# A change to a kernel

A Trainium2 kernel in raw Bass. Each change is traced through the code before it is run; then its result is given, and at the end why.

## The inputs

From the reference program:

~~~python
D_MODEL = 1024
BATCH = 1
SEQ = 512
DEPTH = 1
DA_HEADS = 8
DA_HEAD_DIM = 64
DA_V_DIM = 2 * DA_HEAD_DIM
DA_QK_WIDTH = DA_HEADS * 2 * DA_HEAD_DIM
DA_V_WIDTH = DA_HEADS * DA_V_DIM
DA_Q_BLOCK = 128
SSD_D_INNER = 2 * D_MODEL
SSD_HEAD_DIM = 64
SSD_HEADS = SSD_D_INNER // SSD_HEAD_DIM
SSD_GROUPS = 4
SSD_HEADS_PER_GROUP = SSD_HEADS // SSD_GROUPS
SSD_D_STATE = 128
SSD_BC_WIDTH = SSD_GROUPS * SSD_D_STATE
SSD_XBC_WIDTH = SSD_D_INNER + 2 * SSD_BC_WIDTH
SSD_CONV = 4
SSD_CHUNK = 256
DT_MIN = 0.001
DT_MAX = 0.1
N_BRANCHES = 2
IN_SPLITS = (DA_QK_WIDTH, DA_QK_WIDTH, DA_V_WIDTH, SSD_D_INNER, SSD_XBC_WIDTH, SSD_HEADS, N_BRANCHES * D_MODEL)
IN_WIDTH = sum(IN_SPLITS)
PEER_N_KEYS = 128
PEER_N_EXPERTS = PEER_N_KEYS * PEER_N_KEYS
PEER_HEADS = 8
PEER_TOPK = 16
PEER_QUERY_DIM = 256
PEER_HALF_DIM = PEER_QUERY_DIM // 2
PEER_TOKEN_BLOCK = 512
ALPHA = (2 * DEPTH) ** 0.25
BETA = (8 * DEPTH) ** -0.25
EPS = 1e-5
DEPTH_2 = 2
CHUNK = 64
N_MIXERS = 2
NEG = -1e30
def setup_inputs(seed=0):
    out = dict(first_inputs(seed))
    for name, value in second_inputs(seed + 1).items():
        if name != "x":
            out[name + "_2"] = value
    return out
def setup_inputs(seed=0):
    import zlib
    import numpy as np
    out = dict(_drawn_inputs(seed))
    spreads = {}
    factors = {'b_ada': 5.397,
     'conv_b': 8.0,
     'd_skip': 8.0,
     'ssd_norm_w': 6.539,
     'lambda_q1': 5.484,
     'lambda_k1': 8.0,
     'lambda_q2': 8.0,
     'lambda_k2': 8.0,
     'da_subln_w': 7.525,
     'rw_w2_2': 8.0,
     'rw_a0_2': 8.0,
     'rw_k_k_2': 8.0,
     'rw_k_a_2': 8.0,
     'rw_gn_w_2': 8.0,
     'rw_gn_b_2': 23.952,
     'ml_conv_b_2': 8.0,
     'ml_b_i_2': 64.0,
     'ml_hn_w_2': 8.0}
    for name, (base, spread) in spreads.items():
        noise = np.random.default_rng([zlib.crc32(name.encode()), seed]).standard_normal(out[name].shape)
        drawn = base * np.exp(spread * noise) if base else spread * noise
        out[name] = jnp.asarray(drawn.astype(out[name].dtype))
    for name, factor in factors.items():
        out[name] = (out[name] * factor).astype(out[name].dtype)
    return out
~~~

## The kernel

This version passes the check below. Parts that the changes do not touch are left out, as marked.

~~~python
from contextlib import ExitStack
import numpy as np
import concourse.bass as bass
from concourse import mybir
ALU = mybir.AluOpType
ACT = mybir.ActivationFunctionType
AX_X = mybir.AxisListType.X
F32 = mybir.dt.float32
F32R = mybir.dt.float32r
I32 = mybir.dt.int32
U32 = mybir.dt.uint32
P = 128
S = 512
# ... lines 14 to 57 left out
    def sb(self, name, shape, dt=F32):
        return self.ctx.enter_context(self.nc.sbuf_tensor(f"{self.name}_{name}", shape, dt))
# ... lines 60 to 86 left out
        last = nc.tensor.matmul(out, w[:, k], x[:, k], start=(k == 0), stop=(k == n - 1))
# ... lines 88 to 92 left out
        last = nc.tensor.matmul(out, w[1][:, k], x[0][:, k], start=False, stop=(k == n - 1))
# ... lines 94 to 101 left out
        act_s, silu_done, stepped, summed, biased, piece_scaled, piece_added, masked = (ph.sem(n) for n in (
            "act", "silu_done", "stepped", "summed", "biased", "piece_scaled", "piece_added", "masked"))
# ... lines 104 to 234 left out
HALF = ADA_CHUNK // 2
# ... lines 236 to 248 left out
        last = nc.tensor.matmul(out[:, n:n + 1], part[:, n * P:(n + 1) * P], C.ones[:, 0:1], start=True, stop=True)
# ... lines 250 to 260 left out
    at = 48 * layer
# ... lines 262 to 277 left out
        at = slice(tb * P, (tb + 1) * P)
# ... lines 279 to 290 left out
        self.order = order
        self.index = {(name, j): n for n, (name, j, _) in enumerate(order)}
        self.who = {(name, j): w for name, j, w in order}
        self.place, counts = {}, {}
# ... lines 295 to 312 left out
    first = sum(counts[:i])
    return list(range(first, first + counts[i]))
def branch_rounds():
    order = [("dt", 0, "v")]
    def add(n, *steps):
        order.extend((name, n, who) for name, who in steps)
    for i in range(BR_SLOTS + 1):
        p, cur = i - 1, i < BR_SLOTS
# ... lines 321 to 373 left out
    R = Rounds(branch_rounds())
# ... lines 375 to 391 left out
        chain_s = ph.sem("chain")
# ... lines 393 to 410 left out
        mx, nb, sums, rec = (ph.sb(n, [P, 8]) for n in ("mx", "nb", "sums", "rec"))
# ... lines 412 to 415 left out
        bank = ph.ps("bank", [P, BANKS, S])
        gacc = ph.ps("gacc", [P, S])
        flat = C.H[:].rearrange("p a n -> p (a n)")
        ea, at = flat[:, 0:20 * P], flat[:, 20 * P:30 * P]
        t0, t1, dt, cum, one = (yo[0:32, 0], yo[0:32, 1], yo[0:32, 2], yo[0:32, 3], sqb[0:32])
        def of(name, n):
            return bank[:, R.index[name, n] % BANKS]
# ... lines 423 to 498 left out
                def result(name, n):
                    pe.wait_ge(kept_s if R.who[name, n] == "s" else kept_v, R.place[name, n])
# ... lines 501 to 670 left out
                def keep(name, n, dst, func=ACT.Copy, part=slice(None), **kw):
                    act.wait_ge(rounds, R.index[name, n] + 1)
                    nc.scalar.activation(dst, of(name, n)[:, part], func, **kw).then_inc(kept_s, 1)
# ... lines 674 to 829 left out
                def read(name, n):
                    dve.wait_ge(rounds, R.index[name, n] + 1)
                    return of(name, n)
                def kept(ins, name, n):
                    ins.then_inc(kept_v, 1)
                    dve.wait_ge(kept_v, R.place[name, n])
# ... lines 836 to 891 left out
                def output_inverse(p):
                    dve.wait_ge(kept_s, R.place["os", p])
                    nc.vector.reciprocal(small[:, 1], small[:, 0]).then_inc(o_inv, 1)
# ... lines 895 to 975 left out
    for sb in range(TB):
        last = nc.vector.tensor_scalar(e[:, cb_slice(sb)], rows[:, sb * P:S], col(sb), 0.0, ALU.subtract, ALU.min)
# ... lines 978 to 982 left out
def mix_phase(nc, io, C, late):
    W = MIX_TILES
    T = len(W)
    BANKS, SLOTS, STAGE, RING, PARTS, LAG = 5, 2, 4, 3, 4, 3
# ... lines 987 to 1012 left out
        bank = ph.ps("bank", [P, BANKS, S])
# ... lines 1014 to 1018 left out
        def of(kind, i):
            return bank[:, number(kind, i) % BANKS]
# ... lines 1021 to 1219 left out
        x_high, x_low, w_high, w_low, projected, kept, squared, added, summed = (ph.sem(n) for n in (
            "x_high", "x_low", "w_high", "w_low", "projected", "kept", "squared", "added", "summed"))
# ... lines 1222 to 1224 left out
        sq, total = ph.sb("sq", [P, 2, S]), ph.sb("total", [P, S])
# ... lines 1226 to 1307 left out
HEADS_PEER, TOPK = 8, 16
# ... lines 1309 to 1320 left out
SCORE_TILES = 144
GATE_BLOCK = 32
GROUP = 4
# ... lines 1324 to 1330 left out
FIRST_DOTS, HEAD_DOTS, LAST_DOTS = 8, 12, 4
# ... lines 1332 to 1338 left out
    first = FIRST_DOTS + HEAD_DOTS * (i - 2)
# ... lines 1340 to 1375 left out
def peer_phase(nc, io, C):
    SLOTS, BANKS, LOADS = 4, 2, 3
# ... lines 1378 to 1383 left out
    GATE_CUT = BLOCKS // GATE_PARTS
# ... lines 1385 to 1402 left out
        chain_s, tabled = ph.sem("chain"), ph.sem("tabled")
# ... lines 1404 to 1418 left out
        index = ph.sb("index", [P, TB, 2, TOPK], U32)
# ... lines 1420 to 1422 left out
        place = ph.sb("place", [P, 3, TB, TOPK], U32)
# ... lines 1424 to 1428 left out
        first, second = ph.sb("first", [P, 2 * GROUP, P]), ph.sb("second", [P, 2 * GROUP, P])
# ... lines 1430 to 1440 left out
        sq = words[:, 0:4 * S].rearrange("p (r n) -> p r n", n=S)
# ... lines 1442 to 2030 left out
CHUNK = 64
CHUNKS = S // CHUNK
# ... lines 2033 to 2036 left out
DOWN_PARTS = [(0, 8), (8, 8), (16, 6)]
FF_UNITS = UP_TILES + len(DOWN_PARTS) * KT
def swiglu_phase(nc, io, C, layer):
    with Phase(nc, f"ff{layer}") as ph:
        BANKS, SLOTS = 4, 2
# ... lines 2042 to 2058 left out
        row, sq, total, tmp = prod[:, 0], act_sb, prod[:, 0], C.H
# ... lines 2060 to 2279 left out
def rwkv_project_phase(nc, io, C, rkv, wl, al, gl, gl2):
    TILES, SLOTS, BANKS, STAGE, RING = 24, 2, 4, 4, 12
# ... lines 2282 to 2286 left out
    with Phase(nc, "rwproj") as ph:
# ... lines 2288 to 2290 left out
        (small_loaded, diff_s, small_mixed, small_done, mixed, x_high, x_low, freed, w_high, w_low, projected, kept) = (
            ph.sem(n) for n in ("small_loaded", "diff", "small_mixed", "small_done", "mixed", "x_high", "x_low", "freed",
                                "w_high", "w_low", "projected", "kept"))
# ... lines 2294 to 2310 left out
        with ph.block() as block:
# ... lines 2312 to 2436 left out
            def _(act):
# ... lines 2438 to 2468 left out
                for t in range(TILES):
# ... lines 2470 to 2476 left out
                    nc.scalar.activation(rkv[:, t], acc[:, t % BANKS], ACT.Copy).then_inc(kept, 1)
                    if m == 1 and n < 2:
                        for k in range(RING - KT):
                            high(KT * (n + 1) + k)
# ... lines 2481 to 2521 stand in the diff
    for name, j, _ in order:
        size = 2 if name in RW_PAIRED else 1
# ... lines 2524 to 2526 left out
        first[name, j] = at
# ... lines 2528 to 2532 left out
def rwkv_heads_phase(nc, io, C, rkv, wl, al, gl, gl2):
    R = Rounds(rwkv_order())
    FIRST, OWNERS = rwkv_banks(R.order)
    HALVES = (slice(0, 64), slice(64, 128))
# ... lines 2537 to 2546 stand in the diff
        T = {n: ph.sb(n, [P, 2, S]) for n in ("sgw", "a", "sq", "cum", "ce", "dc", "kk", "k2", "ka", "bt", "bon", "AT",
                                              "akt", "x", "y", "q", "bhm", "khm", "vtm", "ht")}
        SAME = {"kt": "sgw", "arb": "a", "rt": "cum", "at": "ce", "kh": "dc", "ark": "kk", "atm": "k2", "bh": "ka",
                "ft": "AT", "m1": "akt", "st": "akt", "p": "x", "qm": "q"}
# ... lines 2551 to 2564 stand in the diff
        def buf(name, j):
            return T[name][:, j % 2]
        def chunked(x):
            return x.rearrange("p (c t) -> p c t", t=CHUNK)
        def halves(x):
            return x.rearrange("p (r n) -> p r n", r=2)
        def blocks(x):
            return x.rearrange("p (r m t) -> p r m t", r=2, t=CHUNK)
        def by_parity(x):
            return x.rearrange("p (m b t) -> p b m t", b=2, t=CHUNK)
        def rows_of(name, h, c):
            return c % 2 if name in BY_TIME or name in BY_TIME_TURNED else h
        def columns_of(name, h, c):
# ... lines 2578 to 2583 left out
            else:
                at = c * CHUNK
# ... lines 2586 to 2593 stand in the diff
            return rkv[:, 8 + j]
        def v_of(j):
            return rkv[:, 16 + j]
        def of(name, j):
            at = FIRST[name, j]
            return bank[:, at:at + 2, 0:HALF] if name in RW_PAIRED else bank[:, at]
        def like(name, x):
            return halves(x) if name in RW_PAIRED else x
        def blocks_of(x):
            return x.rearrange("p r (m t) -> p r m t", t=CHUNK)
        def wide(m):
            return m.unsqueeze(1).broadcast_to([P, CHUNKS, CHUNK])
        def wide_blocks(m):
            return m.unsqueeze(1).unsqueeze(1).broadcast_to([P, 2, CHUNKS // 2, CHUNK])
        with ph.block() as block:
# ... lines 2609 to 2615 left out
            def _(pe):
                issued = iter(R.order)
                def result(name, j):
                    pe.wait_ge(kept_s if R.who[name, j] == "s" else kept_v, R.place[name, j])
                def begin(name, j):
# ... lines 2621 to 2624 left out
                def paired(first, rows, out_half, c):
                    at = (c // 2) * CHUNK
                    return bank[HALVES[out_half], first + rows, at:at + CHUNK]
                def product_of(name, j, left, right):
# ... lines 2629 to 2641 left out
                def turn_heads(name, j, src):
# ... lines 2643 to 2648 left out
                def lora(name, j):
# ... lines 2650 to 2657 left out
                def head_sums(name, j, src):
# ... lines 2659 to 2663 left out
                def block_sums(name, j, src):
                    nc.tensor.matmul(bank[:, begin(name, j)], C.ones_bd[:], src, start=True, stop=True).then_inc(rounds, 1)
                def inputs_of_state(j, c):
                    for h in range(2):
                        out = gy[HALVES[h], c % 2, 0:CHUNK]
                        nc.tensor.matmul(out, piece("bhm", j, h, c), piece("qm", j, h, c), start=True, stop=False)
                        last = nc.tensor.matmul(out, piece("khm", j, h, c), piece("vtm", j, h, c), start=False,
                                                stop=(c == 0))
                    last.then_inc(g_ready if c == 0 else given, 1)
                def chain(j, c):
# ... lines 2674 to 2680 stand in the diff
                    if c == 1:
                        result("ft", j)
                    pe.wait_ge(states, 7 * j + c)
                    pe.wait_ge(given, 6 * j + c)
                    for h in range(2):
                        last = nc.tensor.matmul(gy[HALVES[h], c % 2, 0:CHUNK], piece("ft", j, h, c),
                                                piece("st", j, h, c), start=False, stop=True)
                    last.then_inc(chained, 1)
# ... lines 2689 to 2720 stand in the diff
                    result(f"x{n}", i)
                    out = bank[:, begin(f"y{n}", i)]
# ... lines 2723 to 2726 left out
                def grow(i, n):
                    result(f"q{n}", i)
# ... lines 2729 to 2835 stand in the diff
                    act.wait_ge(rounds, R.index[name, j] + 1)
                    src = of(name, j) if part is None else of(name, j)[:, part]
                    nc.scalar.activation(like(name, dst), src, func, **kw).then_inc(kept_s, 1)
                def square_keys(j):
                    nc.scalar.activation(buf("sq", j), k_of(j), ACT.Square, scale=C.v("k_k", j)).then_inc(squared, 1)
                def decay_rate(j):
                    keep("lw", j, buf("sgw", j), ACT.Sigmoid, bias=C.v("w0", j))
                def in_rate(j):
                    keep("la", j, buf("a", j), ACT.Sigmoid, bias=C.v("a0", j))
                def gates(j):
                    if j >= 3:
                        act.wait_ge(pair_done, j - 2)
                    keep("lg", j, gate[:, j % 3])
                def key_norms(j):
# ... lines 2850 to 2856 stand in the diff
                    cum = buf("cum", j)
# ... lines 2858 to 2866 stand in the diff
                def output_spread(j):
                    keep("va", j, norm[:, 1, j % 2], ACT.Sqrt, part=slice(0, 8), scale=1.0 / CHUNK, bias=eps[:])
                def expand(made, j, which, dst, done):
                    act.wait_ge(made, j + 1)
                    nc.scalar.activation(dst.rearrange("p (n d) -> p n d", d=CHUNK),
                                         inv[:, which, j % 2].unsqueeze(2).broadcast_to([P, 8, CHUNK]), ACT.Copy
# ... lines 2873 to 2932 stand in the diff
                    pool.wait_ge(kept_v, R.place["at", i])
# ... lines 2934 to 2940 stand in the diff
                link = Chain(dve, chain_s)
                tt = nc.vector.tensor_tensor
                stt = nc.vector.scalar_tensor_tensor
                def read(name, j):
                    dve.wait_ge(rounds, R.index[name, j] + 1)
                    return of(name, j)
                def kept(ins, name, j):
                    ins.then_inc(kept_v, 1)
                    dve.wait_ge(kept_v, R.place[name, j])
                def masked(name, j, dst, mask):
                    kept(tt(blocks(buf(dst, j)), blocks_of(read(name, j)), wide_blocks(mask), ALU.mult), name, j)
                def first_inverse(j):
# ... lines 2953 to 2955 left out
                def grown(name, j):
                    x = by_parity(buf("x", j))
                    kept(tt(x, x, blocks_of(read(name, j)), ALU.add), name, j)
                def decays_of(j):
                    dve.wait_ge(kept_s, R.place["lw", j])
                    link(nc.vector.tensor_tensor_scan(buf("cum", j), C.carry[:], buf("sgw", j), 0.0, ALU.mult, ALU.add))
                    link(tt(buf("ce", j), buf("cum", j), buf("sgw", j), ALU.subtract))
                    cum = chunked(buf("cum", j))
                    tt(chunked(buf("dc", j)), cum[:, :, CHUNK - 1:CHUNK].broadcast_to([P, CHUNKS, CHUNK]), cum,
                       ALU.subtract).then_inc(decays, 1)
                def key_inverse(j):
# ... lines 2967 to 2969 left out
                def weighted_keys(j):
                    dve.wait_ge(kept_s, R.place["la", j])
                    link(nc.vector.tensor_scalar(buf("k2", j), buf("a", j), -1.0, C.v("k_a", j), ALU.add, ALU.mult))
                    link(stt(out=buf("k2", j), in0=buf("k2", j), scalar=1.0, in1=k_of(j), op0=ALU.add, op1=ALU.mult))
# ... lines 2974 to 2979 stand in the diff
                    stt(out=buf("at", j), in0=buf("kk", j), scalar=-1.0, in1=buf("ce", j), op0=ALU.mult, op1=ALU.mult)
                    tt(buf("bt", j), buf("ka", j), buf("sgw", j), ALU.mult).then_inc(at_bt, 1)
                def bonus_factors(j):
                    stt(out=buf("sq", j), in0=r_of(j), scalar=C.v("r_k", j), in1=buf("k2", j), op0=ALU.mult,
                        op1=ALU.mult).then_inc(rk_made, 1)
                def reading_factors(j):
                    dve.wait_ge(exps, 5 * j + 5)
                    tt(buf("rt", j), r_of(j), buf("cum", j), ALU.mult).then_inc(rt_made, 1)
                def key_factors(j):
                    tt(buf("kt", j), buf("k2", j), buf("sgw", j), ALU.mult).then_inc(kt_made, 1)
                def end_factors(j):
                    tt(buf("bh", j), buf("ka", j), buf("dc", j), ALU.mult)
                    tt(buf("kh", j), buf("k2", j), buf("dc", j), ALU.mult).then_inc(bh_kh, 1)
                def first_state(j):
                    dve.wait_ge(g_ready, j + 1)
                    nc.vector.tensor_copy(buf("st", j)[:, CHUNK:2 * CHUNK], gy[:, 0, 0:CHUNK]).then_inc(states, 1)
                def next_state(j, c):
                    dve.wait_ge(chained, 6 * j + c)
# ... lines 2998 to 3004 stand in the diff
                def output_inverse(j):
                    dve.wait_ge(kept_s, R.place["va", j])
                    nc.vector.reciprocal(inv[:, 1, j % 2], norm[:, 1, j % 2]).then_inc(inv_v, 1)
                def output(j):
# ... lines 3009 to 3017 left out
                link(nc.vector.memset(lower64[:], 0.0))
# ... lines 3019 to 3087 stand in the diff
    tiles = []
    for i in range(ML_PAIRS):
        tiles += [("q", i), ("k", i), ("v", 2 * i), ("v", 2 * i + 1), ("g", 2 * i), ("g", 2 * i + 1)]
    return tiles + [("y", t) for t in range(KT)]
def mlstm_rounds():
    order = [("nf", 0, "v"), ("gi", 0, "s"), ("gf", 0, "s")]
    def add(n, *steps):
        order.extend((name, n, who) for name, who in steps)
    for i in range(ML_PAIRS + 1):
        p, cur = i - 1, i < ML_PAIRS
# ... lines 3098 to 3134 left out
def mlstm_phase(nc, io, C):
    R = Rounds(mlstm_rounds())
    W = mlstm_tiles()
    BANKS, SLOTS = 8, 2
    PAIRS, LAST = ML_PAIRS, ML_PAIRS - 1
# ... lines 3140 to 3150 left out
        chain_s = ph.sem("chain")
# ... lines 3152 to 3161 left out
        num, sq, frow = (ph.sb(n, [P, 2, S]) for n in ("num", "sq", "frow"))
# ... lines 3163 to 3169 left out
        bank = ph.ps("bank", [P, BANKS, S])
# ... lines 3171 to 3173 left out
        def of(name, n):
            return bank[:, R.index[name, n] % BANKS]
# ... lines 3176 to 3178 left out
        def buf(h):
            return h % 4
# ... lines 3181 to 3211 left out
                def result(name, n):
                    pe.wait_ge(kept_s if R.who[name, n] == "s" else kept_v, R.place[name, n])
# ... lines 3214 to 3361 left out
                def keep(name, n, dst, func=ACT.Copy):
                    act.wait_ge(rounds, R.index[name, n] + 1)
                    nc.scalar.activation(dst, of(name, n), func).then_inc(kept_s, 1)
# ... lines 3365 to 3658 left out
        def sb(name, shape):
            return ctx.enter_context(nc.sbuf_tensor(name, shape, F32))
# ... lines 3661 to 3671 left out
        def sb(name, shape, dt=F32):
            return ctx.enter_context(nc.sbuf_tensor(name, shape, dt))
# ... lines 3674 to 3678 left out
        self.keep, self.keep64, self.strict = sb("keep", [P, P]), sb("keep64", [P, 64]), sb("strict", [P, P])
        self.level = sb("level", [P, 6, P])
# ... lines 3681 to 3697 left out
        C = Consts(nc, ctx)
# ... lines 3699 to 3781 left out
~~~

## The check

Each version is built for the chip and then run in the instruction-level simulator with its race detector on. The run must end, and the outputs must be finite and agree with the reference within bounds. A version can fail by a data race, a semaphore race, a deadlock, NaN or inf, wrong values, a read of memory that it has not written, or a refusal by the build. The simulator fills memory that was never written with NaN and refuses most reads of bytes that still belong to an earlier tile. The race detector takes semaphore waits and drains, with what follows from them, as order. Queue order serves between TensorE's matmuls and transposes, except in the row-tile case below; on another engine it does not order a compute instruction's write after an earlier compute instruction's read, whatever the distance. It also counts as data races, when nothing orders them, two engines on one PSUM bank and 32-partition quadrant, reads included; two matmuls from different row tiles of one tiling mode into one bank and quadrant; and two Pool instructions in which different Q7 cores both read or both write the same 16 partitions, the cores being counted from each operand's start partition. A wait on an engine's compute instruction covers its earlier compute instructions. Most reads of SBUF or PSUM bytes last written under another tensor's name are refused, padding included.

## Change 1, to the kernel above

~~~diff
--- before.py
+++ after.py
@@ -2481,41 +2481,45 @@
 RW_PAIRS = KT
 RW_BANKS = 6
 RW_PAIRED = {"at", "x0", "akt", "x1", "x2", "x3", "x4", "x5", "q1", "q2", "q3", "q4", "q5", "m1", "arb", "ark", "p", "qm",
-             "ht", "ft"}
+             "ht", "ft", "yw"}
+def rwkv_rounds():
+    for i in range(-1, RW_PAIRS + 2):
+        yield i, *(0 <= j < RW_PAIRS for j in (i + 1, i, i - 1, i - 2))
 def rwkv_order():
     order = []
     def add(j, *steps):
-        order.extend((name, j, who) for name, who in steps)
-    add(0, ("lw", "s"), ("la", "s"), ("lg", "s"), ("nk", "s"), ("nb", "v"))
-    for i in range(RW_PAIRS):
-        prv, nxt = i > 0, i + 1 < RW_PAIRS
-        add(i, ("at", "v"), ("x0", "v"), ("akt", "v"), ("bhm", "s"), ("khm", "s"), ("bo", "v"), ("q1", "s"), ("y0", "s"),
-            ("vtm", "s"), ("atm", "s"), ("x1", "v"), ("m1", "s"), ("q2", "s"), ("y1", "s"))
-        if nxt:
-            add(i + 1, ("lw", "s"))
-        add(i, ("x2", "v"))
-        add(i, ("q3", "s"), ("y2", "s"))
-        if nxt:
-            add(i + 1, ("lg", "s"))
+        if 0 <= j < RW_PAIRS:
+            order.extend((name, j, who) for name, who in steps)
+    for i, *_ in rwkv_rounds():
+        n, p, o = i + 1, i - 1, i - 2
+        add(i, ("at", "v"))
+        add(p, ("x4", "v"))
+        add(n, ("nk", "s"))
+        add(i, ("x0", "v"))
+        add(n, ("lw", "s"))
+        add(p, ("q5", "s"))
+        add(o, ("vb", "v"))
+        add(p, ("y4", "s"))
+        add(n, ("lg", "s"))
+        add(p, ("x5", "v"))
+        add(i, ("y0", "s"))
+        add(p, ("y5", "s"))
+        add(i, ("q1", "s"), ("akt", "v"))
+        add(p, ("p", "s"), ("qm", "s"))
+        add(i, ("x1", "v"))
+        add(p, ("ft", "s"), ("ht", "v"), ("yw", "s"))
+        add(i, ("q2", "s"), ("y1", "s"))
+        add(n, ("la", "s"))
+        add(i, ("bhm", "s"), ("arb", "v"), ("x2", "v"))
+        add(n, ("nb", "v"))
+        add(i, ("ark", "v"), ("atm", "s"), ("y2", "s"), ("q3", "s"))
+        add(p, ("yb", "v"))
+        add(i, ("m1", "s"))
+        add(n, ("vtm", "s"))
         add(i, ("x3", "v"))
-        if nxt:
-            add(i + 1, ("la", "s"))
-        add(i, ("q4", "s"), ("y3", "s"), ("x4", "v"))
-        if prv:
-            add(i - 1, ("mu", "v"))
-        add(i, ("arb", "v"), ("q5", "s"), ("y4", "s"))
-        if nxt:
-            add(i + 1, ("nk", "s"))
-        if prv:
-            add(i - 1, ("va", "s"))
-        add(i, ("x5", "v"), ("ark", "v"), ("y5", "s"))
-        if nxt:
-            add(i + 1, ("nb", "v"))
-        add(i, ("p", "s"), ("qm", "s"))
-        if prv:
-            add(i - 1, ("vb", "v"))
-        add(i, ("ht", "v"), ("ft", "s"))
-    add(RW_PAIRS - 1, ("mu", "v"), ("va", "s"), ("vb", "v"))
+        add(p, ("mu", "v"))
+        add(i, ("q4", "s"), ("khm", "s"), ("y3", "s"), ("bo", "v"))
+        add(p, ("va", "s"))
     return order
 def rwkv_banks(order):
     first, owners, last, at = {}, {}, {}, 0
@@ -2537,10 +2541,10 @@
     HALF = S // 2
     with Phase(nc, "rw") as ph:
         names = ("out_loaded", "masks", "rounds", "kept_s", "kept_v", "squared", "exps", "decays", "inv_k", "at_bt",
-                 "kt_made", "bh_kh", "rt_made", "rk_made", "levels", "g_ready", "given", "y_within", "states", "chained", "y_ready",
-                 "y_kept", "squares", "inv_v", "rows_k", "rows_v", "pair_done")
+                 "kt_made", "bh_kh", "rt_made", "rk_made", "levels", "g_ready", "given", "states", "chained",
+                 "squares", "inv_v", "rows_k", "rows_v", "pair_done")
         (out_loaded, masks, rounds, kept_s, kept_v, squared, exps, decays, inv_k, at_bt, kt_made, bh_kh, rt_made,
-         rk_made, levels, g_ready, given, y_within, states, chained, y_ready, y_kept, squares, inv_v, rows_k, rows_v, pair_done) = (
+         rk_made, levels, g_ready, given, states, chained, squares, inv_v, rows_k, rows_v, pair_done) = (
             ph.sem(n) for n in names)
         chain_s = ph.sem("chain")
         w2, a2, g2, g2b = lora_weights(C)
@@ -2551,14 +2555,13 @@
         T.update({n: T[m] for n, m in SAME.items()})
         gate = ph.sb("gate", [P, 3, S])
         lev = ph.sb("lev", [P, 2, S])
-        wc = ph.sb("wc", [P, 2, CHUNKS])
+        wc = ph.sb("wc", [P, 3, CHUNKS])
         norm, inv = ph.sb("norm", [P, 2, 2, 8]), ph.sb("inv", [P, 2, 2, 8])
         eps = ph.sb("eps", [P, 1])
         strict64, ident64 = ph.sb("strict64", [P, CHUNK]), ph.sb("ident64", [P, CHUNK])
         level64, lower64 = ph.sb("level64", [P, 6, CHUNK]), ph.sb("lower64", [P, CHUNK])
         bank = ph.ps("bank", [P, RW_BANKS, S])
         gy = ph.ps("gy", [P, 2, S])
-        ybank = gy[:, :, HALF:S]
         BY_TIME = {"AT", "akt", "arb", "ark", "p", "qm"}
         BY_TIME_TURNED = {"x", "bhm", "khm", "vtm"}
         BY_HEAD_PARITY = {"q", "m1", "ht", "ft"}
@@ -2586,8 +2589,8 @@
             return slice(at, at + CHUNK)
         def piece(name, j, h, c):
             return T[name][HALVES[rows_of(name, h, c)], j % 2, columns_of(name, h, c)]
-        def level_piece(n, h, c):
-            return lev[HALVES[c % 2], n % 2, columns_of("AT", h, c)]
+        def level_piece(i, n, h, c):
+            return lev[HALVES[c % 2], (5 * i + n) % 2, columns_of("AT", h, c)]
         def r_of(j):
             return rkv[:, j]
         def k_of(j):
@@ -2674,7 +2677,7 @@
                     if c == 0:
                         result("qm", j)
                         if j:
-                            pe.wait_ge(y_kept, j)
+                            pe.wait_ge(states, 7 * j)
                         inputs_of_state(j, 0)
                         inputs_of_state(j, 1)
                         return
@@ -2689,32 +2692,32 @@
                     if c < CHUNKS - 2:
                         inputs_of_state(j, c + 1)
                 def outputs_within(j):
+                    result("qm", j)
                     result("ark", j)
-                    pe.wait_ge(states, 7 * j + 7)
+                    first = begin("yw", j)
                     for c in range(CHUNKS):
-                        at = (c // 2) * CHUNK
                         for h in range(2):
-                            out = ybank[HALVES[h], c % 2, at:at + CHUNK]
-                            nc.tensor.matmul(out, piece("qm", j, h, c), piece("arb", j, h, c), start=(c < 2), stop=False)
+                            out = paired(first, c % 2, h, c)
+                            nc.tensor.matmul(out, piece("qm", j, h, c), piece("arb", j, h, c), start=True, stop=False)
                             last = nc.tensor.matmul(out, piece("vtm", j, h, c), piece("ark", j, h, c), start=False,
-                                                    stop=False)
-                    last.then_inc(y_within, 1)
+                                                    stop=True)
+                    last.then_inc(rounds, 1)
                 def outputs_before(j):
                     result("ht", j)
-                    pe.wait_ge(y_within, j + 1)
+                    pe.wait_ge(states, 7 * j + 7)
+                    out = bank[:, begin("yb", j)]
                     for c in range(1, CHUNKS):
-                        at = (c // 2) * CHUNK
                         for h in range(2):
-                            last = nc.tensor.matmul(ybank[HALVES[h], c % 2, at:at + CHUNK], piece("st", j, h, c),
-                                                    piece("ht", j, h, c), start=False, stop=(c >= CHUNKS - 2))
-                    last.then_inc(y_ready, 1)
+                            last = nc.tensor.matmul(out[HALVES[h], c * CHUNK:(c + 1) * CHUNK], piece("st", j, h, c),
+                                                    piece("ht", j, h, c), start=True, stop=True)
+                    last.then_inc(rounds, 1)
                 def level(i, n):
                     result(f"x{n - 1}", i)
                     pe.wait_ge(levels, 5 * i + n)
                     first = begin(f"q{n}", i)
                     for c in range(CHUNKS):
                         for h in range(2):
-                            last = nc.tensor.matmul(paired(first, c % 2, h, c), level_piece(n, h, c), piece("x", i, h, c),
+                            last = nc.tensor.matmul(paired(first, c % 2, h, c), level_piece(i, n, h, c), piece("x", i, h, c),
                                                     start=True, stop=True)
                     last.then_inc(rounds, 1)
                 def turned(i, n):
@@ -2729,107 +2732,110 @@
                     result(f"y{n - 1}", i)
                     product_of(f"x{n}", i, "y", "q")
                 pe.wait_ge(masks, 1)
-                for name in ("lw", "la", "lg"):
-                    lora(name, 0)
-                pe.wait_ge(squared, 1)
-                head_sums("nk", 0, buf("sq", 0))
-                pe.wait_ge(rows_k, 1)
-                turn("nb", 0, buf("ka", 0))
-                for i in range(RW_PAIRS):
-                    prv, nxt = i > 0, i + 1 < RW_PAIRS
-                    pe.wait_ge(at_bt, i + 1)
-                    product_of("at", i, "bt", "at")
-                    product_of("x0", i, "at", "bt")
+                for i, nxt, cur, prv, old in rwkv_rounds():
+                    if cur:
+                        pe.wait_ge(at_bt, i + 1)
+                        product_of("at", i, "bt", "at")
                     if prv:
-                        chain(i - 1, 1)
-                    pe.wait_ge(kt_made, i + 1)
-                    product_of("akt", i, "kt", "at")
-                    pe.wait_ge(bh_kh, i + 1)
-                    turn("bhm", i, buf("bh", i))
-                    turn("khm", i, buf("kh", i))
-                    if prv:
-                        chain(i - 1, 2)
-                    pe.wait_ge(rk_made, i + 1)
-                    block_sums("bo", i, buf("sq", i))
-                    level(i, 1)
-                    turned(i, 0)
-                    if prv:
-                        chain(i - 1, 3)
-                    turn("vtm", i, v_of(i))
-                    turn_heads("atm", i, buf("at", i))
-                    grow(i, 1)
-                    if prv:
-                        chain(i - 1, 4)
-                    result("akt", i)
-                    result("vtm", i)
-                    product_of("m1", i, "akt", "vtm")
-                    level(i, 2)
-                    turned(i, 1)
-                    if prv:
-                        chain(i - 1, 5)
-                    if nxt:
-                        lora("lw", i + 1)
-                    grow(i, 2)
-                    if prv:
-                        chain(i - 1, 6)
-                    level(i, 3)
-                    turned(i, 2)
-                    if nxt:
-                        lora("lg", i + 1)
-                    grow(i, 3)
-                    if prv:
-                        outputs_within(i - 1)
-                    if nxt:
-                        lora("la", i + 1)
-                    level(i, 4)
-                    turned(i, 3)
-                    if prv:
-                        outputs_before(i - 1)
-                    grow(i, 4)
-                    if prv:
-                        pe.wait_ge(y_kept, i)
-                        block_sums("mu", i - 1, buf("y", i - 1))
-                    pe.wait_ge(rt_made, i + 1)
-                    product_of("arb", i, "bt", "rt")
-                    level(i, 5)
-                    turned(i, 4)
+                        grow(i - 1, 4)
                     if nxt:
                         pe.wait_ge(squared, i + 2)
                         head_sums("nk", i + 1, buf("sq", i + 1))
+                    if cur:
+                        product_of("x0", i, "at", "bt")
+                    if nxt:
+                        lora("lw", i + 1)
+                    if prv:
+                        level(i - 1, 5)
+                    if old:
+                        pe.wait_ge(rows_v, i - 1)
+                        turn("vb", i - 2, buf("bhm", i - 2))
+                    if prv:
+                        turned(i - 1, 4)
+                    if nxt:
+                        lora("lg", i + 1)
+                    if prv:
+                        grow(i - 1, 5)
+                    if cur:
+                        turned(i, 0)
+                    if prv:
+                        turned(i - 1, 5)
+                    if cur:
+                        level(i, 1)
+                        pe.wait_ge(kt_made, i + 1)
+                        product_of("akt", i, "kt", "at")
+                    if prv:
+                        result("y5", i - 1)
+                        result("atm", i - 1)
+                        product_of("p", i - 1, "y", "atm")
+                        result("m1", i - 1)
+                        product_of("qm", i - 1, "y", "m1")
+                    if cur:
+                        grow(i, 1)
+                    if prv:
+                        result("p", i - 1)
+                        result("bhm", i - 1)
+                        product_of("ft", i - 1, "p", "bhm")
+                        chain(i - 1, 0)
+                        result("arb", i - 1)
+                        product_of("ht", i - 1, "p", "arb")
+                        outputs_within(i - 1)
+                        chain(i - 1, 1)
+                    if cur:
+                        level(i, 2)
+                        turned(i, 1)
+                    if nxt:
+                        lora("la", i + 1)
+                    if cur:
+                        pe.wait_ge(bh_kh, i + 1)
+                        turn("bhm", i, buf("bh", i))
+                    if prv:
+                        chain(i - 1, 2)
+                    if cur:
+                        pe.wait_ge(rt_made, i + 1)
+                        product_of("arb", i, "bt", "rt")
+                    if prv:
+                        chain(i - 1, 3)
+                    if cur:
+                        grow(i, 2)
+                    if prv:
+                        chain(i - 1, 4)
+                    if nxt:
+                        pe.wait_ge(rows_k, i + 2)
+                        turn("nb", i + 1, buf("ka", i + 1))
+                    if cur:
+                        product_of("ark", i, "kt", "rt")
+                    if prv:
+                        chain(i - 1, 5)
+                    if cur:
+                        turn_heads("atm", i, buf("at", i))
+                    if prv:
+                        chain(i - 1, 6)
+                    if cur:
+                        turned(i, 2)
+                        level(i, 3)
+                    if prv:
+                        outputs_before(i - 1)
+                    if cur:
+                        result("akt", i)
+                        result("vtm", i)
+                        product_of("m1", i, "akt", "vtm")
+                    if nxt:
+                        turn("vtm", i + 1, v_of(i + 1))
+                    if cur:
+                        grow(i, 3)
+                    if prv:
+                        result("yb", i - 1)
+                        block_sums("mu", i - 1, buf("y", i - 1))
+                    if cur:
+                        level(i, 4)
+                        turn("khm", i, buf("kh", i))
+                        turned(i, 3)
+                        pe.wait_ge(rk_made, i + 1)
+                        block_sums("bo", i, buf("sq", i))
                     if prv:
                         pe.wait_ge(squares, i)
                         head_sums("va", i - 1, buf("x", i - 1))
-                    grow(i, 5)
-                    product_of("ark", i, "kt", "rt")
-                    turned(i, 5)
-                    if nxt:
-                        pe.wait_ge(rows_k, i + 2)
-                        turn("nb", i + 1, buf("ka", i + 1))
-                    result("y5", i)
-                    result("atm", i)
-                    product_of("p", i, "y", "atm")
-                    result("m1", i)
-                    product_of("qm", i, "y", "m1")
-                    if prv:
-                        pe.wait_ge(rows_v, i)
-                        turn("vb", i - 1, buf("bhm", i - 1))
-                    result("p", i)
-                    result("arb", i)
-                    product_of("ht", i, "p", "arb")
-                    result("bhm", i)
-                    product_of("ft", i, "p", "bhm")
-                    chain(i, 0)
-                last_pair = RW_PAIRS - 1
-                for c in range(1, CHUNKS - 1):
-                    chain(last_pair, c)
-                outputs_within(last_pair)
-                outputs_before(last_pair)
-                pe.wait_ge(y_kept, RW_PAIRS)
-                block_sums("mu", last_pair, buf("y", last_pair))
-                pe.wait_ge(squares, RW_PAIRS)
-                head_sums("va", last_pair, buf("x", last_pair))
-                pe.wait_ge(rows_v, RW_PAIRS)
-                turn("vb", last_pair, buf("bhm", last_pair))
             @block.scalar
             def _(act):
                 def keep(name, j, dst, func=ACT.Copy, part=None, **kw):
@@ -2850,7 +2856,7 @@
                     keep("nk", j, norm[:, 0, j % 2], ACT.Sqrt, part=slice(0, 8))
                 def decay_exps(j):
                     act.wait_ge(decays, j + 1)
-                    for dst, src in ((wc[:, j % 2], chunked(buf("cum", j))[:, :, CHUNK - 1]), (buf("ce", j), buf("ce", j)),
+                    for dst, src in ((wc[:, j % 3], chunked(buf("cum", j))[:, :, CHUNK - 1]), (buf("ce", j), buf("ce", j)),
                                      (buf("dc", j), buf("dc", j))):
                         nc.scalar.activation(dst, src, ACT.Exp, scale=DECAY).then_inc(exps, 1)
                 def total_exps(j):
@@ -2858,9 +2864,13 @@
                     nc.scalar.activation(buf("sgw", j), cum, ACT.Exp, scale=-DECAY).then_inc(exps, 1)
                     act.wait_ge(exps, 5 * j + 4)
                     nc.scalar.activation(cum, cum, ACT.Exp, scale=DECAY).then_inc(exps, 1)
-                def keep_output(j):
-                    act.wait_ge(y_ready, j + 1)
-                    nc.scalar.activation(by_parity(buf("y", j)), blocks_of(ybank), ACT.Copy).then_inc(y_kept, 1)
+                def first_turned(j):
+                    if j >= 2:
+                        act.wait_ge(pair_done, j - 1)
+                    keep("y0", j, buf("y", j))
+                def keep_within(j):
+                    act.wait_ge(rounds, R.index["yw", j] + 1)
+                    nc.scalar.activation(by_parity(buf("y", j)), blocks_of(of("yw", j)), ACT.Copy).then_inc(kept_s, 1)
                 def square_outputs(j):
                     act.wait_ge(kept_v, R.place["mu", j])
                     nc.scalar.activation(buf("x", j), buf("y", j), ACT.Square).then_inc(squares, 1)
@@ -2873,60 +2883,59 @@
                                          ).then_inc(done, 1)
                 act.wait_ge(masks, 1)
                 square_keys(0)
-                decay_rate(0)
-                in_rate(0)
-                gates(0)
-                key_norms(0)
-                expand(inv_k, 0, 0, buf("ka", 0), rows_k)
-                decay_exps(0)
-                total_exps(0)
-                for i in range(RW_PAIRS):
-                    prv, nxt = i > 0, i + 1 < RW_PAIRS
-                    keep("bhm", i, buf("bhm", i))
-                    keep("khm", i, buf("khm", i))
-                    keep("q1", i, buf("q", i))
-                    keep("y0", i, buf("y", i))
-                    keep("vtm", i, buf("vtm", i))
-                    keep("atm", i, buf("atm", i))
-                    keep("m1", i, buf("m1", i))
-                    keep("q2", i, buf("q", i))
-                    keep("y1", i, buf("y", i))
+                for i, nxt, cur, prv, old in rwkv_rounds():
+                    if old:
+                        output_spread(i - 2)
+                        expand(inv_v, i - 2, 1, buf("bhm", i - 2), rows_v)
                     if nxt:
-                        square_keys(i + 1)
+                        key_norms(i + 1)
                         decay_rate(i + 1)
-                    keep("q3", i, buf("q", i))
-                    keep("y2", i, buf("y", i))
+                    if prv:
+                        keep("q5", i - 1, buf("q", i - 1))
+                        keep("y4", i - 1, buf("y", i - 1))
                     if nxt:
                         gates(i + 1)
+                    if cur:
+                        first_turned(i)
+                    if prv:
+                        keep("y5", i - 1, buf("y", i - 1))
+                    if cur:
+                        keep("q1", i, buf("q", i))
+                    if prv:
+                        keep("p", i - 1, buf("p", i - 1))
+                        keep("qm", i - 1, buf("qm", i - 1))
+                        keep("ft", i - 1, buf("ft", i - 1))
+                        keep_within(i - 1)
+                    if cur:
+                        keep("q2", i, buf("q", i))
+                        keep("y1", i, buf("y", i))
+                    if nxt:
+                        expand(inv_k, i + 1, 0, buf("ka", i + 1), rows_k)
                         in_rate(i + 1)
-                    keep("q4", i, buf("q", i))
-                    keep("y3", i, buf("y", i))
-                    if prv:
-                        keep_output(i - 1)
+                    if cur:
+                        keep("bhm", i, buf("bhm", i))
                     if nxt:
                         decay_exps(i + 1)
-                    keep("q5", i, buf("q", i))
-                    keep("y4", i, buf("y", i))
+                        total_exps(i + 1)
+                    if cur:
+                        act.wait_ge(rk_made, i + 1)
+                        keep("atm", i, buf("atm", i))
+                        keep("y2", i, buf("y", i))
+                        keep("q3", i, buf("q", i))
+                        keep("m1", i, buf("m1", i))
                     if nxt:
-                        total_exps(i + 1)
+                        keep("vtm", i + 1, buf("vtm", i + 1))
+                    if cur:
+                        keep("q4", i, buf("q", i))
                     if prv:
                         square_outputs(i - 1)
-                    if nxt:
-                        key_norms(i + 1)
-                    if prv:
-                        output_spread(i - 1)
-                    keep("y5", i, buf("y", i))
-                    if nxt:
-                        expand(inv_k, i + 1, 0, buf("ka", i + 1), rows_k)
-                    if prv:
-                        expand(inv_v, i - 1, 1, buf("bhm", i - 1), rows_v)
-                    keep("p", i, buf("p", i))
-                    keep("qm", i, buf("qm", i))
-                    keep("ft", i, buf("ft", i))
-                keep_output(RW_PAIRS - 1)
-                square_outputs(RW_PAIRS - 1)
-                output_spread(RW_PAIRS - 1)
-                expand(inv_v, RW_PAIRS - 1, 1, buf("bhm", RW_PAIRS - 1), rows_v)
+                    if cur:
+                        keep("khm", i, buf("khm", i))
+                        keep("y3", i, buf("y", i))
+                    if 0 <= i + 2 < RW_PAIRS:
+                        if cur:
+                            act.wait_ge(rounds, R.index["bo", i] + 1)
+                        square_keys(i + 2)
             @block.gpsimd
             def _(pool):
                 for i in range(RW_PAIRS):
@@ -2934,7 +2943,9 @@
                     for n in range(1, 6):
                         if n > 2:
                             pool.wait_ge(rounds, R.index[f"q{n - 2}", i] + 1)
-                        nc.gpsimd.tensor_tensor(chunked(lev[:, n % 2]), chunked(buf("AT", i)), wide(level64[:, n]),
+                        elif i:
+                            pool.wait_ge(rounds, R.index[f"q{n + 3}", i - 1] + 1)
+                        nc.gpsimd.tensor_tensor(chunked(lev[:, (5 * i + n) % 2]), chunked(buf("AT", i)), wide(level64[:, n]),
                                                 ALU.mult).then_inc(levels, 1)
             @block.vector
             def _(dve):
@@ -2974,6 +2985,7 @@
                 def unit_keys(j):
                     kept(stt(out=buf("kk", j), in0=k_of(j), scalar=C.v("k_k", j), in1=read("nb", j), op0=ALU.mult,
                              op1=ALU.mult), "nb", j)
+                def rated_keys(j):
                     link(tt(buf("ka", j), buf("kk", j), buf("a", j), ALU.mult))
                 def first_factors(j):
                     dve.wait_ge(exps, 5 * j + 5)
@@ -2998,7 +3010,11 @@
                     dve.wait_ge(states, 7 * j + c)
                     at = slice(c * CHUNK, (c + 1) * CHUNK)
                     stt(out=buf("st", j)[:, (c + 1) * CHUNK:(c + 2) * CHUNK], in0=buf("st", j)[:, at],
-                        scalar=wc[:, j % 2, c:c + 1], in1=gy[:, c % 2, 0:CHUNK], op0=ALU.mult, op1=ALU.add).then_inc(states, 1)
+                        scalar=wc[:, j % 3, c:c + 1], in1=gy[:, c % 2, 0:CHUNK], op0=ALU.mult, op1=ALU.add).then_inc(states, 1)
+                def output_sum(j):
+                    dve.wait_ge(kept_s, R.place["yw", j])
+                    y = buf("y", j)[:, CHUNK:S]
+                    kept(tt(y, y, read("yb", j)[:, CHUNK:S], ALU.add), "yb", j)
                 def center(j):
                     kept(stt(out=buf("y", j), in0=read("mu", j), scalar=-1.0 / CHUNK, in1=buf("y", j), op0=ALU.mult,
                              op1=ALU.add), "mu", j)
@@ -3019,69 +3035,69 @@
                 link(nc.vector.tensor_copy(lower64[:, 0:CHUNK:2], ident64[:, 1:CHUNK:2]))
                 nc.vector.memset(eps[:], EPS_GN).then_inc(masks, 1)
                 dve.wait_ge(masks, 1)
-                decays_of(0)
-                weighted_keys(0)
-                key_inverse(0)
-                unit_keys(0)
-                first_factors(0)
-                key_factors(0)
-                bonus_factors(0)
-                end_factors(0)
-                for i in range(RW_PAIRS):
-                    prv, nxt = i > 0, i + 1 < RW_PAIRS
+                for i, nxt, cur, prv, old in rwkv_rounds():
+                    if cur:
+                        first_factors(i)
+                        end_factors(i)
+                    if prv:
+                        kept(tt(buf("bon", i - 1), v_of(i - 1), read("bo", i - 1), ALU.mult), "bo", i - 1)
+                    if cur:
+                        masked("at", i, "AT", strict64[:])
+                    if prv:
+                        grown("x4", i - 1)
+                    if old:
+                        output_inverse(i - 2)
+                    if cur:
+                        first_inverse(i)
+                    if old:
+                        output(i - 2)
+                    if prv:
+                        grown("x5", i - 1)
+                    if cur:
+                        key_factors(i)
+                        bonus_factors(i)
+                        masked("akt", i, "akt", strict64[:])
+                        grown("x1", i)
                     if prv:
                         first_state(i - 1)
-                    masked("at", i, "AT", strict64[:])
-                    first_inverse(i)
+                    if cur:
+                        reading_factors(i)
+                    if prv:
+                        kept(tt(blocks(buf("ht", i - 1)), blocks_of(read("ht", i - 1)), by_parity(buf("rt", i - 1)), ALU.add),
+                             "ht", i - 1)
+                    if nxt:
+                        key_inverse(i + 1)
                     if prv:
                         next_state(i - 1, 1)
-                    masked("akt", i, "akt", strict64[:])
+                    if nxt:
+                        decays_of(i + 1)
                     if prv:
                         next_state(i - 1, 2)
-                    kept(tt(buf("bon", i), v_of(i), read("bo", i), ALU.mult), "bo", i)
-                    if prv:
                         next_state(i - 1, 3)
-                    grown("x1", i)
+                    if cur:
+                        masked("arb", i, "arb", C.keep64[:])
                     if prv:
                         next_state(i - 1, 4)
-                    reading_factors(i)
+                    if cur:
+                        grown("x2", i)
+                    if nxt:
+                        unit_keys(i + 1)
                     if prv:
                         next_state(i - 1, 5)
-                    grown("x2", i)
+                    if cur:
+                        masked("ark", i, "ark", C.keep64[:])
                     if prv:
                         next_state(i - 1, 6)
                     if nxt:
-                        decays_of(i + 1)
-                    grown("x3", i)
-                    grown("x4", i)
+                        weighted_keys(i + 1)
+                    if prv:
+                        output_sum(i - 1)
+                    if nxt:
+                        rated_keys(i + 1)
+                    if cur:
+                        grown("x3", i)
                     if prv:
                         center(i - 1)
-                    if nxt:
-                        weighted_keys(i + 1)
-                    masked("arb", i, "arb", C.keep64[:])
-                    if nxt:
-                        key_inverse(i + 1)
-                    if prv:
-                        output_inverse(i - 1)
-                    grown("x5", i)
-                    masked("ark", i, "ark", C.keep64[:])
-                    if nxt:
-                        bonus_factors(i + 1)
-                        unit_keys(i + 1)
-                        first_factors(i + 1)
-                    if prv:
-                        output(i - 1)
-                    if nxt:
-                        key_factors(i + 1)
-                        end_factors(i + 1)
-                    kept(tt(blocks(buf("ht", i)), blocks_of(read("ht", i)), by_parity(buf("rt", i)), ALU.add), "ht", i)
-                last_pair = RW_PAIRS - 1
-                first_state(last_pair)
-                for c in range(1, CHUNKS - 1):
-                    next_state(last_pair, c)
-                center(last_pair)
-                output_inverse(last_pair)
-                output(last_pair)
 ML_PAIRS = 4
 ML_TILES = 6 * ML_PAIRS
 def mlstm_tiles():
~~~

### Trace

1. Hunks in order.
 - `RW_PAIRED` gains `yw`. `rwkv_rounds` yields i = -1..9 with flags for pairs i+1, i, i-1, i-2. `rwkv_order` is rewritten with new entries `yw`, `yb`.
 - Semaphores `y_within`, `y_ready`, `y_kept` go. `wc` has 3 slots, `ybank` goes, and `level_piece` uses `(5*i+n)%2`.
 - `chain(j,0)` waits `states >= 7*j`.
 - `outputs_within` and `outputs_before` write rounds `yw` (two banks) and `yb` (one).
 - The PE, ACT and DVE loops are reordered. Pool `lev` slots and waits change.
 - `rated_keys` is split from `unit_keys`. `keep_within`, `first_turned` and `output_sum` are new.

2. PE order against the list. The list per round: at, x4(p), nk(n), x0, lw(n), q5(p), vb(o), y4(p), lg(n), x5(p), y0, y5(p), q1, akt, p, qm, x1, ft, ht, yw, q2, y1, la, bhm, arb, x2, nb, ark, atm, y2, q3, yb, m1, vtm(n), x3, mu, q4, khm, y3, bo, va. The PE loop issues `product_of("at")`, `grow(i-1,4)`, `head_sums("nk")`, `x0`, `lora("lw")`, `level(i-1,5)`, `vb`, and so on to `y3`, `bo`, `va`. It matches entry by entry. The trip i=-1 issues nk, lw, lg, la, nb, vtm of pair 0, and i=9 issues vb(7) only.

3. ACT order. The "s" entries are nk, lw, q5, y4, lg, y0, y5, q1, p, qm, ft, yw, q2, y1, la, bhm, atm, y2, q3, m1, vtm, q4, khm, y3, va. The loop keeps the same order. `va(p)` closes round i and is read first in round i+1 by `output_spread(i-2)`, before nk. It agrees.

4. DVE order. The "v" entries are at, x4, x0, vb, x5, akt, x1, ht, arb, x2, nb, ark, yb, x3, mu, bo. The loop reads `bo(i-1)` first in the next round, then at, x4, x0, vb, x5, akt, x1, ht, arb, x2, nb, ark, yb, x3, mu. It agrees, so `R.place` counts are right.

5. Can a side wait close a cycle? Bank tenants are earlier list entries, kept in list order, so only the side waits matter.
 - ACT `expand(inv_v,o)` waits for `output_inverse(o)`, after DVE x4(p). PE issues x4 before nk, and its inputs q4, y3 were kept last round.
 - ACT y0 and lg wait for `pair_done >= i-1`, from output(i-2), which needs vb(o). PE issues vb before both.
 - ACT `expand(inv_k,n)` needs DVE past ht(p), issued before q2.
 - `decay_exps(n)` needs DVE past `next_state(p,1)`, fed by `chain(p,1)` right after yw.
 - PE nb needs `rows_k >= i+2`. DVE reaches `unit_keys` only after `next_state(p,4)`, whose chain 4 precedes nb.
 - `next_state(p,5)` precedes the ark read, and chain 5 follows ark's product, whose bank tenants are earlier list entries.
 - `square_outputs` waits for mu, issued before q4. `square_keys(i+2)` waits for bo(i), issued before va.
 The bank allocator's body is left out; this argument uses only the tenant order.

6. State chain. For j=0, `inputs_of_state(0,0)` gives g_ready=1 and `first_state` gives states=1. chain(0,1) waits states 1, given 1; `next_state(0,6)` gives states 7. chain(1,0) waits states 7, so every reader of both gy banks is finished. Chain c rewrites gy[(c+1)%2] after states 7j+c, which covers `next_state(c-1)`. Row-tile changes in one gy bank pass through `given` or `states`.

7. `yw`. `paired(first, c%2, h, c)` sends row tile c%2 to bank first+c%2, so no bank sees two row tiles. Each start=True clears bits in a bank and quadrant where the former group is already closed; the second matmul then accumulates on its own columns, as the Trainium skill states for the flags. `result("qm")`, `result("ark")` cover arb and vtm, kept earlier on the same engines. `keep_within` reads `[:, at:at+2, 0:HALF]` by parity, so chunk c=2m+b returns to its place.

8. `yb`. Row tile h and output half h: different row tiles use different quadrants. Columns 0:64 are never written. `output_sum` reads only `[:, CHUNK:S]` and waits for `kept_s` of yw first. Chunk 0 of `y` is complete from yw alone. mu waits for `result("yb")`, covering both writers.

9. Two-slot aliases (slot of n equals slot of p).
 - sgw/kt: lw(n) follows ark(p) on PE.
 - a/arb: la(n) follows ht(p) and yw(p).
 - cum/rt: `decays_of(n)` comes after the ht read, closed by its `kept` wait.
 - ce/at and dc/kh: last read by atm(p), khm(p) in the former round.
 - kk/ark: `unit_keys(n)` waits for nb(n), issued after yw(p).
 - k2/atm: `weighted_keys(n)` follows that wait, after product p(p). The ACT write of atm waits `rk_made >= i+1`, after `end_factors`, `key_factors`, `bonus_factors` on DVE.
 - vtm(n): PE issues it after chain 6 and yw(p).
 - AT/ft: at(i) follows the chains of i-2; ft(p) follows q5(p), which needed all its levels.
 - akt/m1/st: st(i-2) is last read at yb(i-2), a round before akt(i).
 - x/p: the square waits for mu, after ft and ht; x0(i+1) follows va.
 - bhm: vb(o) is turned before bhm(i).

10. y, sq, bon, wc, gate. y0(i) takes the slot of pair i-2 after output(i-2). `sq` for i+2 waits for bo(i); at i=-1 it takes an untouched slot. squared is 1 for nk(0), 2 for nk(1). bon(i-1) and the read bon(i-2) are different slots. wc slot n%3 differs from p%3; its former owner i-2 finished last round. gate(i+1) shares a slot with i-2 and waits for pair_done i-1. The body of `output` is left out; the old gate wait implies one increment per pair.

11. Pool. With k=5i+n, slot k%2 was last read by level k-2. n=1 waits for q4(i-1), n=2 for q5(i-1), n=3 for q1(i). All are right, and q5(i-1) needs no level of pair i.

12. Does `end_factors(i)` directly after `first_factors(i)` race? bt reads `ka`, then bh writes `ka`, no wait between. Read strictly, queue order does not cover this. The old prologue had bt reading `sgw` with kt writing it next, and bh reading `dc` with kh writing it, equally without waits. The detector accepted those on the same engine, so a flag here is improbable but leaves some doubt. Later rewrites of `sgw` have the at(i) wait between.

13. First trip reads. `first_factors(0)` needs kk, ka (linked in `rated_keys`) and exps 5, all from i=-1. `rated_keys` reads `a` after the la wait of `weighted_keys`. No fresh bytes are read.

14. Weighing. Order lists, semaphore totals and aliases agree. The riskiest new access is the `ka` overwrite of step 12; next is y0 over pair i-2's output, closed by `act.wait_ge(pair_done, j - 1)`. The forecast is a pass, with a data race as the residual risk.

Verdict before the run: it passes the check (chance of passing: 83 in 100).

### Result

The version passed the check. It also gave the right result on a Trainium2 chip.

## Why change 1 passed

A near version failed with a data race:

~~~text
RaceCondition: Single-core race (core 0)
READ(rw_wc) without proper synchronization with prior op WRITE(rw_wc) which is Activation instruction #1353, but this READ is only synchronized with Activation instructions through #1347.
Prior Instruction I-26008 : ACT Activation wait:S[rw_decays]>=3 out=[dt.float32@rw_wc_set:[[16, 128], [1, 8]]] in=[dt.float32@rw_cum_set+63:[[1024, 128], [64, 8]], 0, -0.6065306597126334, 0] func=ActivationFunctionType.Exp  update:S[rw_exps]++1
[cut]
~~~

From that version to this one:

~~~diff
--- before.py
+++ after.py
@@ -2556,5 +2556,5 @@
         gate = ph.sb("gate", [P, 3, S])
         lev = ph.sb("lev", [P, 2, S])
-        wc = ph.sb("wc", [P, 2, CHUNKS])
+        wc = ph.sb("wc", [P, 3, CHUNKS])
         norm, inv = ph.sb("norm", [P, 2, 2, 8]), ph.sb("inv", [P, 2, 2, 8])
         eps = ph.sb("eps", [P, 1])
@@ -2857,5 +2857,5 @@
                 def decay_exps(j):
                     act.wait_ge(decays, j + 1)
-                    for dst, src in ((wc[:, j % 2], chunked(buf("cum", j))[:, :, CHUNK - 1]), (buf("ce", j), buf("ce", j)),
+                    for dst, src in ((wc[:, j % 3], chunked(buf("cum", j))[:, :, CHUNK - 1]), (buf("ce", j), buf("ce", j)),
                                      (buf("dc", j), buf("dc", j))):
                         nc.scalar.activation(dst, src, ACT.Exp, scale=DECAY).then_inc(exps, 1)
@@ -3011,5 +3011,5 @@
                     at = slice(c * CHUNK, (c + 1) * CHUNK)
                     stt(out=buf("st", j)[:, (c + 1) * CHUNK:(c + 2) * CHUNK], in0=buf("st", j)[:, at],
-                        scalar=wc[:, j % 2, c:c + 1], in1=gy[:, c % 2, 0:CHUNK], op0=ALU.mult, op1=ALU.add).then_inc(states, 1)
+                        scalar=wc[:, j % 3, c:c + 1], in1=gy[:, c % 2, 0:CHUNK], op0=ALU.mult, op1=ALU.add).then_inc(states, 1)
                 def output_sum(j):
                     dve.wait_ge(kept_s, R.place["yw", j])
~~~

The riskiest storage is `wc`, because `decay_exps(i + 1)` now runs beside the state chain of pair i-1. DVE issues `decays_of(i + 1)` between `next_state(i - 1, 1)` and `next_state(i - 1, 2)`. Its `decays` increment frees ACT to write `wc` while `next_state(i - 1, 2)` to `next_state(i - 1, 6)` still have to read theirs.

With two slots, pairs i+1 and i-1 share one. The near version's message shows this. The prior write waits `rw_decays>=3`, so it is `decay_exps(2)`, and its output `rw_wc_set` has row step 16 and no offset: two slots of eight, slot 0. The reader's instruction is cut, but it is likely a `next_state(0, c)` with c from 2 on, reading slot 0.

`wc[:, j % 3]` on both sides, with `[P, 3, CHUNKS]`, separates them: pair 2 writes slot 2, pair 0 reads slot 0. The slot's previous owner is pair i-2, whose `next_state(i - 2, 6)` precedes `decays_of(i + 1)` on DVE, so `act.wait_ge(decays, j + 1)` covers it. The deciding rule, from the message, is that a read needs order with the write to its bytes; the slot distance comes from the code.

The trace in hindsight. The forecast was right. Step 10 decided it for the real risk: "wc slot n%3 differs from p%3", with the former owner finished a round earlier. It did not say where in the chain the write falls. Step 5 left the bank allocator aside, since its body is left out; step 10 inferred the `pair_done` count of `output` from the old gate wait; step 12 rested on a guess about the detector, drawn from the old prologue. The pass shows that the detector accepts `bh` overwriting `ka` directly after `bt` reads it, and that no deadlock arose. The chip run gave the right result, but proves no ordering rule for that pair.

To carry over. When a software-pipelined loop moves a producer for pair i+1 ahead of the last reads of pair i-1, recount each `j % 2` buffer: two slots put both pairs on the same bytes. Check every write and read uses the new slot count, and that a wait covers the slot's previous owner.
